# Compact retention state with per-head matmuls, query rope moved later, and retuned interleaving of background work and PSUM tags

A Trainium2 kernel in Tile, reviewed for correctness before it was run.

## The reference

~~~python
import jax
import jax.numpy as jnp
from jax import lax
import numpy as np
D_MODEL = 1024
BATCH = 1
SEQ = 1024
DEPTH = 2
CHUNK = 64
Q_BLOCK = 128
EPS = 1e-6
ROPE_THETA = 10000.0
RET_HEADS = 4
RET_HEAD_DIM = 64
RET_WIDTH = RET_HEADS * RET_HEAD_DIM
MLA_HEADS = 8
MLA_NOPE = 64
MLA_ROPE = 32
MLA_V = 64
MLA_WIDTH = MLA_HEADS * MLA_V
MLA_Q_RANK = 256
MLA_KV_RANK = 128
GLA_HEADS = 4
GLA_DK = 32
GLA_DV = 64
GLA_KWIDTH = GLA_HEADS * GLA_DK
GLA_WIDTH = GLA_HEADS * GLA_DV
GLA_GATE_RANK = 16
GLA_TAU = 16.0
MIX_WIDTH = RET_WIDTH + MLA_WIDTH + GLA_WIDTH
RET_SPLIT = (RET_WIDTH, RET_WIDTH, RET_WIDTH, RET_WIDTH)
MLA_SPLIT = (MLA_Q_RANK, MLA_KV_RANK, MLA_ROPE, MLA_WIDTH)
GLA_SPLIT = (GLA_KWIDTH, GLA_KWIDTH, GLA_WIDTH, GLA_GATE_RANK, GLA_WIDTH)
IN_COLS = sum(RET_SPLIT) + sum(MLA_SPLIT) + sum(GLA_SPLIT)
kernel_name = "hybrid_retention_mla_gla_streaming_block"
def rms_norm(x, w=None):
    xf = x.astype(jnp.float32)
    y = xf * lax.rsqrt(jnp.mean(xf * xf, axis=-1, keepdims=True) + EPS)
    if w is not None:
        y = y * w.astype(jnp.float32)
    return y.astype(x.dtype)
def split_cols(t, sizes):
    cuts = [int(s) for s in np.cumsum(sizes)[:-1]]
    return jnp.split(t, cuts, axis=-1)
def to_heads(t, n_heads):
    b, s, _ = t.shape
    return t.reshape(b, s, n_heads, -1)
def rope(x, pos):
    half = x.shape[-1] // 2
    inv = ROPE_THETA ** (-jnp.arange(half, dtype=jnp.float32) / half)
    ang = pos.astype(jnp.float32)[..., None] * inv
    cos = jnp.cos(ang)[:, :, None, :]
    sin = jnp.sin(ang)[:, :, None, :]
    x1 = x[..., :half].astype(jnp.float32)
    x2 = x[..., half:].astype(jnp.float32)
    out = jnp.concatenate([x1 * cos - x2 * sin, x2 * cos + x1 * sin], axis=-1)
    return out.astype(x.dtype)
def chunk_states(u, a):
    u_t = jnp.moveaxis(u, 1, 0)
    a_t = jnp.moveaxis(a, 1, 0)
    def step(s, inp):
        ui, ai = inp
        return ai[..., None] * s + ui, s
    _, s_prev = lax.scan(step, jnp.zeros_like(u_t[0]), (u_t, a_t))
    return jnp.moveaxis(s_prev, 0, 1)
def retention(q, k, v):
    b, s, h, d = q.shape
    dv = v.shape[-1]
    nc = s // CHUNK
    f32 = jnp.float32
    log_gamma = jnp.log1p(-jnp.exp2(-5.0 - jnp.arange(h, dtype=f32)))
    q = q.astype(f32).reshape(b, nc, CHUNK, h, d)
    k = k.astype(f32).reshape(b, nc, CHUNK, h, d) * (d ** -0.5)
    v = v.astype(f32).reshape(b, nc, CHUNK, h, dv)
    idx = jnp.arange(CHUNK, dtype=f32)
    decay = jnp.exp(log_gamma[:, None, None] * jnp.abs(idx[:, None] - idx[None, :]))
    scores = jnp.einsum('bnihd,bnjhd->bnhij', q, k) * decay
    intra = jnp.einsum('bnhij,bnjhe->bnihe', scores, v)
    k_w = jnp.exp((CHUNK - 1.0 - idx)[:, None] * log_gamma[None, :])
    u = jnp.einsum('bnjhd,jh,bnjhe->bnhde', k, k_w, v)
    a = jnp.broadcast_to(jnp.exp(CHUNK * log_gamma)[:, None], (b, nc, h, d))
    s_prev = chunk_states(u, a)
    q_w = jnp.exp((idx + 1.0)[:, None] * log_gamma[None, :])
    inter = jnp.einsum('bnihd,ih,bnhde->bnihe', q, q_w, s_prev)
    return (intra + inter).reshape(b, s, h, dv)
def mla(q_lat, kv_lat, k_rope, q_norm_w, w_uq, kv_norm_w, w_ukv, pos):
    b, s, _ = q_lat.shape
    q = (rms_norm(q_lat, q_norm_w) @ w_uq).reshape(b, s, MLA_HEADS, MLA_NOPE + MLA_ROPE)
    q_nope = q[..., :MLA_NOPE]
    q_pe = rope(q[..., MLA_NOPE:], pos)
    kv = (rms_norm(kv_lat, kv_norm_w) @ w_ukv).reshape(b, s, MLA_HEADS, MLA_NOPE + MLA_V)
    k_nope = kv[..., :MLA_NOPE]
    v = kv[..., MLA_NOPE:]
    k_pe = rope(k_rope[:, :, None, :], pos)[:, :, 0, :]
    scale = (MLA_NOPE + MLA_ROPE) ** -0.5
    key_chunk = jnp.arange(s) // CHUNK
    nb = s // Q_BLOCK
    qn_b = jnp.moveaxis(q_nope.reshape(b, nb, Q_BLOCK, MLA_HEADS, MLA_NOPE), 1, 0)
    qp_b = jnp.moveaxis(q_pe.reshape(b, nb, Q_BLOCK, MLA_HEADS, MLA_ROPE), 1, 0)
    starts = jnp.arange(nb, dtype=jnp.int32) * Q_BLOCK
    def block(args):
        qn, qp, i0 = args
        sc = (jnp.einsum('bqhd,bkhd->bhqk', qn, k_nope)
              + jnp.einsum('bqhd,bkd->bhqk', qp, k_pe)).astype(jnp.float32) * scale
        q_chunk = (i0 + jnp.arange(Q_BLOCK)) // CHUNK
        mask = key_chunk[None, :] <= q_chunk[:, None]
        sc = jnp.where(mask, sc, -jnp.inf)
        p = jax.nn.softmax(sc, axis=-1).astype(v.dtype)
        return jnp.einsum('bhqk,bkhe->bqhe', p, v)
    out = lax.map(block, (qn_b, qp_b, starts))
    return jnp.moveaxis(out, 0, 1).reshape(b, s, MLA_WIDTH)
def gla(q, k, v, g_low, w_g2, b_g2):
    b, s, h, dk = q.shape
    dv = v.shape[-1]
    nc = s // CHUNK
    f32 = jnp.float32
    log_a = jax.nn.log_sigmoid((g_low @ w_g2 + b_g2).astype(f32)) / GLA_TAU
    cum = jnp.cumsum(log_a.reshape(b, nc, CHUNK, h, dk), axis=2)
    q = q.astype(f32).reshape(b, nc, CHUNK, h, dk)
    k = k.astype(f32).reshape(b, nc, CHUNK, h, dk) * (dk ** -0.5)
    v = v.astype(f32).reshape(b, nc, CHUNK, h, dv)
    e_pos = jnp.exp(cum)
    e_neg = jnp.exp(-cum)
    q_pos = q * e_pos
    past = jnp.einsum('bnihd,bnjhd->bnhij', q_pos, k * e_neg)
    fut = jnp.einsum('bnihd,bnjhd->bnhij', q * e_neg, k * e_pos)
    idx = jnp.arange(CHUNK)
    attn = jnp.where(idx[:, None] >= idx[None, :], past, fut)
    intra = jnp.einsum('bnhij,bnjhe->bnihe', attn, v)
    last = cum[:, :, -1]
    u = jnp.einsum('bnjhd,bnjhe->bnhde', k * jnp.exp(last[:, :, None] - cum), v)
    s_prev = chunk_states(u, jnp.exp(last))
    inter = jnp.einsum('bnihd,bnhde->bnihe', q_pos, s_prev)
    return (intra + inter).reshape(b, s, h, dv)
def setup_inputs(seed: int = 0) -> dict:
    key = jax.random.key(seed)
    ks = jax.random.split(key, 16)
    f32 = jnp.float32
    def normal(k, shape, scale):
        return jax.random.normal(k, shape, f32) * scale
    def gain(k, shape):
        return 1.0 + 0.02 * jax.random.normal(k, shape, f32)
    x = normal(ks[0], (BATCH, SEQ, D_MODEL), 1.0)
    c = normal(ks[1], (BATCH, D_MODEL), 1.0)
    offset = jax.random.randint(ks[2], (BATCH, 1), 0, 4096, dtype=jnp.int32)
    positions = offset + jnp.arange(SEQ, dtype=jnp.int32)[None, :]
    norm_w = gain(ks[3], (DEPTH, D_MODEL))
    ada_w = normal(ks[4], (DEPTH, D_MODEL, 3 * D_MODEL), 0.5 * D_MODEL ** -0.5)
    ada_b = normal(ks[5], (DEPTH, 3 * D_MODEL), 0.02)
    w_in = normal(ks[6], (DEPTH, D_MODEL, IN_COLS), D_MODEL ** -0.5)
    mla_q_norm = gain(ks[7], (DEPTH, MLA_Q_RANK))
    w_uq = normal(ks[8], (DEPTH, MLA_Q_RANK, MLA_HEADS * (MLA_NOPE + MLA_ROPE)), MLA_Q_RANK ** -0.5)
    mla_kv_norm = gain(ks[9], (DEPTH, MLA_KV_RANK))
    w_ukv = normal(ks[10], (DEPTH, MLA_KV_RANK, MLA_HEADS * (MLA_NOPE + MLA_V)), MLA_KV_RANK ** -0.5)
    gla_w_g2 = normal(ks[11], (DEPTH, GLA_GATE_RANK, GLA_KWIDTH), GLA_GATE_RANK ** -0.5)
    gla_b_g2 = normal(ks[12], (DEPTH, GLA_KWIDTH), 0.02)
    gla_norm = gain(ks[13], (DEPTH, GLA_DV))
    w_out = normal(ks[14], (DEPTH, MIX_WIDTH, D_MODEL), MIX_WIDTH ** -0.5)
    final_norm = gain(ks[15], (D_MODEL,))
    return {"x": x, "c": c, "positions": positions, "norm_w": norm_w, "ada_w": ada_w,
            "ada_b": ada_b, "w_in": w_in, "mla_q_norm": mla_q_norm, "w_uq": w_uq,
            "mla_kv_norm": mla_kv_norm, "w_ukv": w_ukv, "gla_w_g2": gla_w_g2,
            "gla_b_g2": gla_b_g2, "gla_norm": gla_norm, "w_out": w_out,
            "final_norm": final_norm}
def reference(x, c, positions, norm_w, ada_w, ada_b, w_in, mla_q_norm, w_uq, mla_kv_norm,
              w_ukv, gla_w_g2, gla_b_g2, gla_norm, w_out, final_norm):
    b, s, _ = x.shape
    c_act = jax.nn.silu(c)
    for l in range(DEPTH):
        shift, scale, gate = jnp.split(c_act @ ada_w[l] + ada_b[l], 3, axis=-1)
        h = rms_norm(x, norm_w[l]) * (1.0 + scale[:, None, :]) + shift[:, None, :]
        proj = h @ w_in[l]
        ret_p, mla_p, gla_p = split_cols(proj, (sum(RET_SPLIT), sum(MLA_SPLIT), sum(GLA_SPLIT)))
        rq, rk, rv, rz = split_cols(ret_p, RET_SPLIT)
        r_o = retention(rope(to_heads(rq, RET_HEADS), positions),
                        rope(to_heads(rk, RET_HEADS), positions),
                        to_heads(rv, RET_HEADS))
        r_o = rms_norm(r_o).astype(x.dtype).reshape(b, s, RET_WIDTH)
        mq, mkv, mkr, mz = split_cols(mla_p, MLA_SPLIT)
        m_o = mla(mq, mkv, mkr, mla_q_norm[l], w_uq[l], mla_kv_norm[l], w_ukv[l], positions)
        gq, gk, gv, gg, gz = split_cols(gla_p, GLA_SPLIT)
        g_o = gla(to_heads(gq, GLA_HEADS), to_heads(gk, GLA_HEADS), to_heads(gv, GLA_HEADS),
                  gg, gla_w_g2[l], gla_b_g2[l])
        g_o = rms_norm(g_o, gla_norm[l]).astype(x.dtype).reshape(b, s, GLA_WIDTH)
        mixed = jnp.concatenate([r_o * jax.nn.silu(rz), m_o * jax.nn.silu(mz),
                                 g_o * jax.nn.silu(gz)], axis=-1)
        x = x + gate[:, None, :] * (mixed @ w_out[l])
    return rms_norm(x, final_norm)
_drawn_inputs = setup_inputs
def setup_inputs(seed=0):
    import zlib
    import numpy as np
    out = dict(_drawn_inputs(seed))
    spreads = {}
    factors = {'norm_w': 7.575,
     'ada_b': 2.802,
     'mla_q_norm': 8.0,
     'w_uq': 2.831,
     'mla_kv_norm': 8.0,
     'gla_b_g2': 8.0,
     'gla_norm': 8.0,
     'final_norm': 2.865}
    for name, (base, spread) in spreads.items():
        noise = np.random.default_rng([zlib.crc32(name.encode()), seed]).standard_normal(out[name].shape)
        drawn = base * np.exp(spread * noise) if base else spread * noise
        out[name] = jnp.asarray(drawn.astype(out[name].dtype))
    for name, factor in factors.items():
        out[name] = (out[name] * factor).astype(out[name].dtype)
    return out
~~~

## The kernel before

This version passed the check below.

Parts that the change does not touch are left out, as marked.

~~~python
from collections import deque
from contextlib import ExitStack, nullcontext
import numpy as np
import concourse.bass as bass
from concourse import mybir
F32 = mybir.dt.float32
F32R = mybir.dt.float32r
I32 = mybir.dt.int32
AF = mybir.ActivationFunctionType
ALU = mybir.AluOpType
AX = mybir.AxisListType
S = 1024
D = 1024
DEPTH = 2
KT = D // 128
EPS = 1e-6
RH, RD = 4, 64
MH, NOPE, ROPE, MV = 8, 64, 32, 64
GH, GDK, GDV = 4, 32, 64
CHUNK = 64
ATT_SCALE = float((NOPE + ROPE) ** -0.5)
NEG = -3.0e38
NEG_MASK = -1.0e30
TABLES = "natural_log_exp_and_others"
NS = 30
NP = 18
NSTK = 3
CHUNKS = "efgkno"
FOLLOW = (4, 5, 6, 7)
LAG = 7
SHIFT_PE = 5
MAXW = 1.35
RW = (16, 4)
RQ, RK, RV, RZ = 0, 256, 512, 768
RVW = 304
MQ, MKV, MKR, MZ = 1024, 1280, 1408, 1440
GQ, GK, GV, GG, GZ = 1952, 2080, 2208, 2464, 2480
def _mtiles():
    t = {}
    halves = np.arange(RH)[:, None] * RD + np.arange(32)[None, :]
    for n, o in (("rq", RQ), ("rk", RK)):
        t[n + "1"] = (o + halves).reshape(-1)
        t[n + "2"] = (o + 32 + halves).reshape(-1)
    for i in range(2):
        t[f"rz{i}"] = RZ + 128 * i + np.arange(128)
        t[f"gz{i}"] = GZ + 128 * i + np.arange(128)
        t[f"mq{i}"] = MQ + 128 * i + np.arange(128)
    t["mkv"] = MKV + np.arange(128)
    for i in range(4):
        t[f"mz{i}"] = MZ + 128 * i + np.arange(128)
    t["gq"] = GQ + np.arange(128)
    t["gk"] = GK + np.arange(128)
    return t
MT = _mtiles()
MIDX = {n: i for i, n in enumerate(MT)}
# ... lines 56 to 83 left out
CST, COFF, MSK, INV = _constants()
# ... lines 85 to 91 left out
MROWS = _mask_rows()
def host_layout(x, c, positions, norm_w, ada_w, ada_b, w_in, mla_q_norm, w_uq, mla_kv_norm,
                w_ukv, gla_w_g2, gla_b_g2, gla_norm, w_out, final_norm):
    A = {}
    f = np.float32
    L = DEPTH
# ... lines 98 to 128 left out
VO = {}
# ... lines 130 to 134 left out
class Builder:
    def __init__(self, tc, A, dbg=None):
# ... lines 137 to 139 left out
        self.lab = ""
    def nm(self, b):
        self.n += 1
        return f"{self.lab}{b}_{self.n}"
    def sl(self, shape=(128, 1024), dt=F32, name="s"):
        return self.sp.tile(list(shape), dt, tag="s", name=self.nm(name))
    def pt(self, shape=(128, 512), dt=F32, name="p"):
        return self.pp.tile(list(shape), dt, tag="p", name=self.nm(name))
    def wt(self, tag, shape=(128, 1024)):
        return self.wp.tile(list(shape), F32R, tag=tag, name=self.nm(tag))
    def sm(self, shape, name="sm", dt=F32):
        return self.smp.tile(list(shape), dt, tag=f"sm{int(np.prod(shape[1:]))}", name=self.nm(name))
    def ps(self, tag="mm", shape=(128, 512)):
        return self.psp[tag].tile(list(shape), F32, tag=tag, name=self.nm("ps" + tag))
    def run(self):
        tc, nc = self.tc, self.nc
        with ExitStack() as es:
            pool = lambda n, b, **k: es.enter_context(tc.tile_pool(name=n, bufs=b, **k))
# ... lines 158 to 163 left out
            P = bass.MemoryType.PSUM
# ... lines 165 to 177 left out
    def start(self):
        nc, A = self.nc, self.A
        V, P = nc.vector, nc.gpsimd
        dma = nc.sync.dma_start
        pos = self.pt(dt=I32, name="pos")
        self.vec = self.cp.tile([128, A["vec"].shape[1]], F32, name="vec")
        self.c = self.cp.tile([128, CST.shape[1]], F32, name="cst")
        self.msk = self.cp.tile([128, CHUNK], I32, name="msk")
        self.ones = self.cp.tile([128, 128], F32, name="ones")
        self.eps = self.cp.tile([128, 1], F32, name="eps")
        self.reset = self.cp.tile([128, 4, CHUNK], F32, name="reset")
        self.silc = self.cp.tile([128, KT], F32, name="silc")
        self.silrow = self.cp.tile([128, KT, 128], F32, name="silrow").rearrange("p k j -> p (k j)")
# ... lines 191 to 315 left out
        for n, o, r in (("r", 0, 32), ("m", 32, 16)):
            self.tab[n] = []
            for t in (kk, s):
                d = self.dp.tile([128, S], F32, name=self.nm("tab"))
# ... lines 320 to 382 left out
    def rstd_newton(self, y, ss, d, t):
        V = self.nc.vector
        V.scalar_tensor_tensor(t, ss, d * EPS, t, ALU.add, ALU.mult)
        V.scalar_tensor_tensor(y, t, 1.5, y, ALU.subtract, ALU.mult, reverse0=True)
    def split(self, hi, lo, src, eng=None):
        nc = self.nc
        nc.scalar.copy(hi, src)
# ... lines 390 to 397 left out
    def ahead(self):
        lab = self.lab
        if self.loaded:
# ... lines 401 to 403 left out
            for st, w in tiles:
# ... lines 405 to 410 left out
                with self.tc.issue_after(self.evict.ins) if self.evict else nullcontext():
                    self.split(hi[:, :w], lo[:, :w], st[:, :w])
                self.ready[key].append((hi, lo))
        if self.plan and self.plan[0]:
# ... lines 415 to 417 left out
            for ap in aps:
                w = ap.shape[1]
                if key in self.kept:
                    st = self.sl(name="wst")
                elif w == RVW:
                    st = self.pt((128, w), name="wst")
                else:
                    st = self.wp.tile([128, 1024], F32, tag="wst", name=self.nm("wst"), bufs=2)
                self.nc.sync.dma_start(st[:, :w], ap)
                tiles.append((st, w))
            self.loaded.append((key, tiles))
        self.lab = lab
# ... lines 430 to 453 left out
    def tick(self):
        lab = self.lab
        for t in list(self.tasks):
            t[1] -= 1
            while t in self.tasks and t[1] <= 0:
                self.step(t)
        self.lab = lab
    def step(self, t):
        w = next(t[0], None)
        if w is None:
            self.tasks.remove(t)
        else:
            t[1] += w
    def drain(self, t):
        lab = self.lab
        while t in self.tasks:
            self.step(t)
        self.lab = lab
    def mm3(self, ps, lh, ll, rh, rl, start, stop):
        mm = self.nc.tensor.matmul
        mm(ps, lh, rh, start=start, stop=False)
        mm(ps, lh, rl, start=False, stop=False)
        self.last = mm(ps, ll, rh, start=False, stop=stop)
    def next_chunk(self, at):
        if self.chunks and at in CHUNKS:
            self.ada(*self.chunks.popleft())
    def ada(self, l, ch):
        nc = self.nc
        self.lab = "ada_"
        t = self.sm([128, 8])
        for j in range(4):
            for i in range(2):
                cs = slice(512 * i, 512 * i + 512)
                v = self.gs.tile([128, 512], F32, tag="aw", name=self.nm("aw"), bufs=3)
                nc.sync.dma_start(v, self.A["awc"][6 * l + ch, j][:, cs])
                step = nc.vector.scalar_tensor_tensor(v, v, 1.0, self.silrow[:, cs], ALU.mult, ALU.mult,
                                                      accum_out=t[:, 2 * j + i:2 * j + i + 1])
                self.tc.keep_in_program_order(step)
        nc.vector.tensor_tensor(t[:, 0:4], t[:, 0::2], t[:, 1::2], ALU.add)
        self.ada_out(l, ch, t)
    def ada_out(self, l, ch, ps):
        nc = self.nc
        o = VO["adab"] + 24 * l + 4 * ch
        m = self.mod[l][ch]
        nc.vector.tensor_tensor(m, ps[:, 0:4], self.vec[:, o:o + 4], ALU.add)
        if ch in (2, 3):
            o = VO["normw"] + 8 * l + 4 * (ch - 2)
            nc.vector.scalar_tensor_tensor(m, m, 1.0, self.vec[:, o:o + 4], ALU.add, ALU.mult)
    def modcol(self, l, i):
        return self.mod[l][i // 4][:, i % 4:i % 4 + 1]
    def square(self, k, cs):
        self.lab = "ssq_"
        nc = self.nc
        sq = self.pt((128, cs.stop - cs.start), name="sq")
        nc.scalar.activation(sq, self.x[k][:, cs], AF.Square)
        o = self.ssq.setdefault(cs.start, [])
        if k in (0, KT - 1):
            o.append(sq)
        else:
            nc.vector.tensor_tensor(o[0], o[0], sq, ALU.add)
    def sum_wide(self, out, ss):
        for i, s in enumerate(ss):
            self.nc.tensor.matmul(out, self.ones, s, start=(i == 0), stop=(i == len(ss) - 1))
    def rstd_wide(self, ss, d):
        self.lab = "rstd_"
# ... lines 519 to 522 left out
        return y
    def make_h(self, l, hf, y, ks=range(KT)):
        self.lab = "mkh_"
        nc = self.nc
        ts = []
        def scaled(k):
            ts.append(self.pt(name="ht"))
            nc.vector.scalar_tensor_tensor(ts[-1], self.x[k][:, 512 * hf:512 * hf + 512],
                                           self.modcol(l, 8 + k), y, ALU.mult, ALU.mult)
        scaled(ks[0])
        for i, k in enumerate(ks):
            b, t = self.modcol(l, k), ts[i]
            g = self.sl((128, 2, 512), F32R, "h")
            nc.scalar.activation(g[:, 0, :], t, AF.Identity, bias=b)
            if i + 1 < len(ks):
                scaled(ks[i + 1])
            if l > 0 and i % 2:
                nc.scalar.activation(t, t, AF.Identity, bias=b)
                nc.gpsimd.tensor_tensor(g[:, 1, :], t, g[:, 0, :].bitcast(F32), ALU.subtract)
            else:
                last = nc.vector.scalar_tensor_tensor(g[:, 1, :], t, b, g[:, 0, :].bitcast(F32), ALU.add,
                                                      ALU.subtract)
            self.h[k][hf] = g
# ... lines 546 to 591 left out
    def turn(self, rest, out):
        nc = self.nc
        w = rest.shape[2]
        for hf in range(2):
            yield 22 if hf == 0 else 13
            self.lab = "turn_"
            ps = self.ps()
            for j in range(4):
                nc.tensor.transpose(ps[0:w, 128 * j:128 * j + 128], rest[:, 4 * hf + j, :], self.cst("ident"))
            out.append(self.pt(name="pt"))
            nc.scalar.copy(out[hf][0:w, :], ps[0:w, :])
    def proj_silu(self, l, name):
        z = self.sl(name=name)
        def ev(hf, ps):
            v = z[:, 512 * hf:512 * hf + 512]
            self.evict = self.nc.scalar.copy(v, ps)
            self.silu(v, v, self.pt(name="zt"), self.pt(name="zu"), self.nc.gpsimd)
        self.proj(l, name, ev)
        return z
    def rope(self, x1, x2, tab):
        for hf in range(2):
            hs = slice(512 * hf, 512 * hf + 512)
            self.rope_half(x1[:, hs], x2[:, hs], *[t[:, hs] for t in tab])
    def rope_half(self, x1, x2, co, si, eng=None):
        nc = self.nc
        eng = eng or nc.gpsimd
        a, b = self.pt(name="ra"), self.pt(name="rb")
        eng.tensor_tensor(a, x2, si, ALU.mult)
# ... lines 620 to 622 left out
        nc.vector.tensor_tensor(x2, x2, co, ALU.mult)
        nc.vector.tensor_tensor(x2, x2, b, ALU.add)
    def ret_heads(self, x1, x2):
        nc = self.nc
        out = []
        for a in range(2):
            t = self.sl(name="rh")
            for hh in range(2):
                h = 2 * a + hh
                nc.sync.dma_start(t[64 * hh:64 * hh + 32, :], x1[32 * h:32 * h + 32, :])
                nc.sync.dma_start(t[64 * hh + 32:64 * hh + 64, :], x2[32 * h:32 * h + 32, :])
            out.append(t)
        return out
    def ret_first(self, l, out):
        x = {n: self.sl(name=n) for n in ("rq1", "rq2", "rk1")}
        w = {}
        for hf in range(2):
            for n in x:
                w[n] = self.proj_copy(l, n, out=x[n], halves=(hf,), w=w.get(n))
            if hf == 0:
                self.drain(out)
        return x
    def ret_prep(self, l, tab, x):
        self.rope(x["rq1"], x["rq2"], tab)
        q = self.ret_heads(x["rq1"], x["rq2"])
        x2 = self.proj_copy(l, "rk2")
        self.rope(x["rk1"], x2, tab)
        k = self.ret_heads(x["rk1"], x2)
        return q, k
    def ret_core(self, q, k, v, out):
        nc = self.nc
        mm = nc.tensor.matmul
        qw = self.cst("qw").rearrange("p (a i) -> p a i", a=2)
        dec = self.cst("dec").rearrange("p (h i) -> p h i", h=4)
        o_sg = COFF["sg"][0]
        st = [[self.cp.tile([128, 128], F32, tag=f"rst{i}{a}", name=self.nm("rst")) for a in range(2)]
              for i in range(2)]
        for i in range(2):
            for a in range(2):
                nc.gpsimd.memset(st[i][a], 0.0)
        def scores(t):
            self.lab = "retc_"
            ts = slice(128 * t, 128 * t + 128)
            sx = [self.ps("s", (128, 2, 128)) for _ in range(2)]
            for a in range(2):
                for hh in range(2):
                    r = slice(64 * hh, 64 * hh + 64)
                    mm(sx[hh][:, a, :], k[a][r, ts], q[a][r, ts], start=True, stop=True)
            am = self.pt((128, 4, 128), name="ram")
            for hh in range(2):
                nc.vector.tensor_tensor(am[:, hh::2, :], sx[hh], dec[:, hh::2, :], ALU.mult)
            qs = ks = None
            if t > 0:
                qs = self.pt((128, 2, 128), name="rqs")
                for a in range(2):
                    nc.gpsimd.tensor_tensor(qs[:, a, :], q[a][:, ts], qw[:, a, :], ALU.mult)
            if t < 7:
                kt = self.ps()
                for a in range(2):
                    nc.tensor.transpose(kt[:, 128 * a:128 * a + 128], k[a][:, ts], self.cst("ident"))
                ks = self.pt((128, 256), name="rks")
                nc.vector.tensor_tensor(ks.rearrange("p (h e) -> p h e", h=4),
                                        kt[:, :256].rearrange("p (h e) -> p h e", h=4),
                                        self.cst("kw").unsqueeze(2).to_broadcast([128, 4, 64]), ALU.mult)
            return am, qs, ks
        def values(t, am, qs, ks):
            self.lab = "retc_"
            vt = v[t // 4][:, t % 4, :]
            if t < 7:
                u = self.ps()
                for a in range(2):
                    mm(u[:, 128 * a:128 * a + 128], ks[:, 128 * a:128 * a + 128],
                       vt[:, 128 * a:128 * a + 128], start=True, stop=True)
                for a in range(2):
                    for hh in range(2):
                        r = slice(64 * hh, 64 * hh + 64)
                        src = u[r, 128 * a + 64 * hh:128 * a + 64 * hh + 64]
                        dst = st[(t + 1) % 2][a][r, r]
                        if t == 0:
                            nc.vector.tensor_copy(dst, src)
                        else:
                            nc.vector.scalar_tensor_tensor(dst, st[t % 2][a][r, r],
                                                           self.c[r, o_sg + a:o_sg + a + 1], src,
                                                           ALU.mult, ALU.add)
            o = self.ps("acc")
            for h in range(4):
                mm(o[:, 64 * h:64 * h + 64], am[:, h, :], vt[:, 64 * h:64 * h + 64],
                   start=(h == 0), stop=(t == 0 and h == 3), skip_group_check=True)
            if t > 0:
                for a in range(2):
                    mm(o[:, 128 * a:128 * a + 128], qs[:, a, :], st[t % 2][a], start=False, stop=(a == 1),
                       skip_group_check=True)
            self.head_put(out, t, o)
        nxt = scores(0)
        for t in range(8):
            yield RW[1]
            cur = nxt
            if t < 7:
                nxt = scores(t + 1)
            values(t, *cur)
    def head_put(self, out, t, o):
        if t % 2 == 0:
            out.append(self.pt((128, 2, 256), name="ho"))
        self.nc.scalar.copy(out[-1][:, t % 2, :], o[:, :256])
        if t % 2:
            self.head_norm(out[-1])
    def head_norm(self, o):
        self.lab = "hnorm_"
        nc = self.nc
        v = o.rearrange("p t (h e) -> p (t h) e", e=64)
        sq = self.pt((128, 8, 64), name="hsq")
        nc.scalar.activation(sq, v, AF.Square)
        ss, y, t = self.sm([128, 8]), self.sm([128, 8]), self.sm([128, 8])
        nc.vector.tensor_reduce(ss, sq, AX.X, ALU.add)
        self.rstd(y, ss, 64.0, t)
        nc.gpsimd.tensor_tensor(v, v, y.unsqueeze(2).to_broadcast([128, 8, 64]), ALU.mult)
    def head_out(self, l, o, mixed, ks, w=None):
        nc = self.nc
        for hf in range(2):
            for a in range(2):
                self.lab = "hout_"
                ps = self.ps("acc")
                for tt in range(4):
                    nc.tensor.transpose(ps[:, 128 * tt:128 * tt + 128],
                                        o[2 * hf + tt // 2][:, tt % 2, 128 * a:128 * a + 128], self.cst("ident"))
                m = mixed[ks[a]][:, 512 * hf:512 * hf + 512]
                if w is None:
                    nc.vector.tensor_tensor(m, ps, m, ALU.mult)
                else:
                    nc.vector.scalar_tensor_tensor(m, ps, w, m, ALU.mult, ALU.mult)
                yield 2
        for k in ks:
            nc.sync.dma_start(self.md[l][k], mixed[k])
            mixed[k] = None
    def gla_prep(self, l, q, k, res):
# ... lines 758 to 764 left out
        for z in kp + ka:
            for a in range(2):
                nc.gpsimd.memset(z[64 * a:64 * a + 64, :, 64 - 64 * a:128 - 64 * a], 0.0)
        ea = self.gs.tile([128, 24], F32, tag="gea", name=self.nm("gea"), bufs=1)
        res += [qp, qb, qn, kp, ka, km, kl, ea]
        inv = 1.0 / 16.0
        V, P = nc.vector, nc.gpsimd
        pairs = lambda v: v.rearrange("p (t c j) -> p t c j", c=2, j=CHUNK)
        for hf in range(2):
            yield 4
            self.lab = "glap_"
            hs = slice(512 * hf, 512 * hf + 512)
            ps = self.ps("acc")
            nc.tensor.matmul(ps, wg[0:48, :], self.ptile[hf][0:48, :], start=True, stop=True)
            z, cum, el = self.pt(name="gz"), self.pt(name="gt"), self.pt(name="gel")
            nc.scalar.activation(z, ps, AF.Identity, bias=self.vcol("gb2", l))
# ... lines 781 to 813 left out
    def gla_core(self, qp, qb, qn, kp, ka, km, kl, ea, v, out):
# ... lines 815 to 829 left out
        def scores(t, bds):
# ... lines 831 to 852 left out
            return ks
        def state(t, ks):
            if t == 7:
                return
# ... lines 857 to 862 left out
            if t:
                nc.vector.scalar_tensor_tensor(um, states[-1], ea[:, 16 + t:17 + t], um, ALU.mult, ALU.add)
            states.append(um)
        def values(t):
            self.lab = "glac_"
            vt, a = v[t // 4][:, t % 4, :], at[t % 2]
            o = self.ps("acc")
            for h in range(4):
                mm(o[:, 64 * h:64 * h + 64], a[:, h, :], vt[:, 64 * h:64 * h + 64], start=(h == 0),
                   stop=(t == 0 and h == 3), skip_group_check=True)
            if t:
                mm(o[:, :256], qp[:, 128 * t:128 * t + 128], states[t], start=False, stop=True,
                   skip_group_check=True)
            self.head_put(out, t, o)
        bds = heads(0)
        yield 5
        ks = scores(0, bds)
        bds = heads(1)
        yield 2
        for t in range(8):
            state(t, ks)
            if t < 7:
                ks = scores(t + 1, bds)
            if t < 6:
                bds = heads(t + 2)
            yield 3
            values(t)
    def lat_norm(self, tiles, wname, wi, d, out):
# ... lines 891 to 893 left out
        for hf in range(2):
            hs = slice(512 * hf, 512 * hf + 512)
            ss = self.pt(name="lss")
            nc.scalar.activation(ss, tiles[0][:, hs], AF.Square)
            if len(tiles) == 2:
                s2 = self.pt(name="lsq")
                nc.scalar.activation(s2, tiles[1][:, hs], AF.Square)
                nc.vector.tensor_tensor(ss, ss, s2, ALU.add)
            sums.append([ss])
        yield 5
        for hf in range(2):
            if hf:
                yield 6
            y = self.rstd_wide(sums[hf], d)
            self.lab = "latn_"
            for i, x in enumerate(tiles):
                f = self.pt(name="lf")
                nc.vector.scalar_tensor_tensor(f, x[:, 512 * hf:512 * hf + 512], self.vcol(wname, wi + i), y,
                                               ALU.mult, ALU.mult)
                g = self.sl((128, 2, 512), F32R, "lat")
                self.split(g[:, 0, :], g[:, 1, :], f, nc.vector if hf else nc.gpsimd)
                out[i][hf] = g
    def uq_mtile(self, w, ql, m, hf, ps):
        wh, wl = w
        for k in range(2):
            o = m * 256 + 128 * k
            g = ql[k][hf]
            self.mm3(ps, wh[:, o:o + 128], wl[:, o:o + 128], g[:, 0, :], g[:, 1, :], k == 0, k == 1)
            self.tick()
    def mla_queries(self, l, ql, tab):
        nc = self.nc
        w, wn = self.weight((l, "uq"))
        self.lab = "mq_"
        for hf in range(2):
            x = []
            for i in range(2):
                ps = self.ps("pj")
                self.uq_mtile(w, ql, i, hf, ps)
                x.append(self.pt(name="qx"))
                nc.scalar.copy(x[i], ps)
            self.q_rope(l, x, hf, *tab[hf])
            self.lab = "mq_"
        yield
        self.lab = "mq_"
        for pr in range(4):
            for hf in range(2):
                ps = self.ps("pj")
                self.uq_mtile(wn, ql, pr, hf, ps)
                self.pair_out(self.qn[l], pr, hf, ps)
    def mla_keys(self, l, kvl):
        (wh, wl), = self.weight((l, "ukvk"))
        self.lab = "mk_"
        for pr in range(4):
            for hf in range(2):
                ps = self.ps(("pj", "s")[hf])
                g, cs = kvl[hf], slice(128 * pr, 128 * pr + 128)
                self.mm3(ps, wh[:, cs], wl[:, cs], g[:, 0, :], g[:, 1, :], True, True)
                self.tick()
                self.pair_out(self.kn[l], pr, hf, ps)
        for hf in range(2):
            self.nc.sync.dma_start(self.ld[l][hf], kvl[hf].bitcast(F32))
    def pair_out(self, dram, pr, hf, ps):
        nc = self.nc
        hi, lo = self.pt(dt=F32R, name="ph"), self.pt(dt=F32R, name="pl")
        self.evict = nc.scalar.copy(hi, ps)
        nc.vector.tensor_tensor(lo, ps, hi.bitcast(F32), ALU.subtract)
        for j, t in enumerate((hi, lo)):
            nc.sync.dma_start(dram[j, 128 * pr:128 * pr + 128, 512 * hf:512 * hf + 512], t.bitcast(F32))
    def q_rope(self, l, x, hf, co, si):
        self.lab = "mrope_"
        nc = self.nc
        hs = slice(512 * hf, 512 * hf + 512)
        self.rope_half(*x, co, si, nc.vector)
        for i in range(2):
            hi, lo = self.pt(dt=F32R, name="qrh"), self.pt(dt=F32R, name="qrl")
            nc.vector.tensor_copy(hi, x[i])
            nc.gpsimd.tensor_tensor(lo, x[i], hi.bitcast(F32), ALU.subtract)
            for j, t in enumerate((hi, lo)):
                nc.sync.dma_start(self.qr[l][i, j, :, hs], t.bitcast(F32))
    def k_rope(self, l, tab):
        self.lab = "mrope_"
        nc = self.nc
        r = slice(0, 48)
        for hf in range(2):
            hs, pt, (co, si) = slice(512 * hf, 512 * hf + 512), self.ptile[hf], tab[hf]
            a, b = self.pt(name="ka"), self.pt(name="kb")
            nc.vector.tensor_tensor(b[0:16, :], pt[32:48, :], si[32:48, :], ALU.mult)
            nc.vector.tensor_tensor(b[32:48, :], pt[0:16, :], si[0:16, :], ALU.mult)
            nc.vector.tensor_tensor(a[r, :], pt[r, :], co[r, :], ALU.mult)
            nc.vector.tensor_tensor(a[0:16, :], a[0:16, :], b[0:16, :], ALU.subtract)
            nc.vector.tensor_tensor(a[32:48, :], a[32:48, :], b[32:48, :], ALU.add)
            hi, lo = self.pt(dt=F32R, name="krh"), self.pt(dt=F32R, name="krl")
            nc.vector.tensor_copy(hi[r, :], a[r, :])
            nc.gpsimd.tensor_tensor(lo[r, :], a[r, :], hi[r, :].bitcast(F32), ALU.subtract)
            for o in (0, 32):
                for j, t in enumerate((hi, lo)):
                    nc.sync.dma_start(self.kr[l][j, o // 2:o // 2 + 16, hs], t[o:o + 16, :].bitcast(F32))
    def head_rows(self, l, h, n, j, t):
        dma = self.nc.sync.dma_start
        t = t.bitcast(F32)
        if n == "q":
            dma(t[0:64, :], self.qn[l][j, 64 * h:64 * h + 64, :])
            for i in range(2):
                dma(t[64 + 16 * i:80 + 16 * i, :], self.qr[l][i, j, 16 * h:16 * h + 16, :])
        else:
            dma(t[0:64, :], self.kn[l][j, 64 * h:64 * h + 64, :])
    def mla_stack(self, l, h):
        nc = self.nc
        if h < NSTK:
            st = {n: self.sl(dt=F32R, name="stk" + n) for n in ("qh", "ql", "kh", "kl")}
            for j, n in enumerate(("kh", "kl")):
                nc.sync.dma_start(st[n][64:96, :].bitcast(F32), self.kr[l][j])
# ... lines 1006 to 1034 left out
    def mla_max(self, l):
# ... lines 1036 to 1046 left out
        def close(h, mx):
# ... lines 1048 to 1054 left out
            mr = self.smp.tile([8, 128], F32R, tag="mr", name=self.nm("mr"), bufs=2)
# ... lines 1056 to 1059 left out
        for h in range(MH):
# ... lines 1061 to 1065 left out
            mx = self.smp.tile([128, 8, 2], F32, tag="mx", name=self.nm("mx"), bufs=2)
# ... lines 1067 to 1154 left out
    def mla(self, l, mixed, kvl, after):
# ... lines 1156 to 1161 left out
        for h, hf in self.units:
# ... lines 1163 to 1168 left out
            after(h, hf)
    def out_gran(self, l, mz, hf, ks):
        self.lab = "gran_"
        for k in ks:
# ... lines 1173 to 1180 left out
    order = (0, 1, 6, 7, 2, 3, 4, 5)
    def out_tile(self, l, cs, m, w):
        hf, n = cs.start // 512, cs.stop - cs.start
        ts = slice(cs.start % 512, cs.start % 512 + n)
# ... lines 1185 to 1194 left out
        self.square(m, cs)
    def out_half(self, l, hf, src=None, mz=None):
        for m in range(KT):
            w, = self.weight((l, f"wo{hf}{m}"))
# ... lines 1199 to 1206 left out
    def out_last(self, l):
# ... lines 1208 to 1220 left out
        self.after_out = self.task(self.out_norm(l, b))
    def out_norm(self, l, cs):
        nc = self.nc
        ssq = self.ssq.pop(cs.start)
        if l + 1 < DEPTH:
            nc.vector.tensor_tensor(ssq[0], ssq[0], ssq[1], ALU.add)
            yield 3 if cs.start else 12
            y = self.rstd_wide(ssq[:1], D)
            yield 6
            hf = cs.start // 512
            with self.tc.high_priority(), self.tc.manual_schedule(engines={mybir.EngineType.DVE}):
                self.make_h(l + 1, hf, y)
# ... lines 1233 to 1235 left out
            return
        n = cs.stop - cs.start
        yield 5
        self.lab = "rstd_"
# ... lines 1240 to 1246 left out
        for k in range(0, KT, w):
            yield 4
            o = self.pt((128, w, n), name="fo")
            for j in range(w):
                nc.vector.scalar_tensor_tensor(o[:, j, :], self.x[k + j][:, cs], self.vcol("fin", k + j), y,
                                               ALU.mult, ALU.mult)
            nc.sync.dma_start(self.A["out"][k:k + w, :, cs].rearrange("k p c -> p k c"), o)
    def body(self):
        nc, A = self.nc, self.A
        dram = lambda shape, n: [self.dp.tile(shape, F32, name=f"{n}{l}") for l in range(DEPTH)]
        self.mod = [[self.cp.tile([128, 4], F32, name=f"mod{l}{c}") for c in range(6)] for l in range(DEPTH)]
        self.xd = self.dp.tile([KT, 128, S], F32, name="xd")
# ... lines 1259 to 1262 left out
        self.qn = dram([2, 512, S], "qn")
        self.kn = dram([2, 512, S], "kn")
        self.mxd = dram([MH, 1, S], "mxd")
        self.mrows = self.dp.tile([2, 9, S], F32, name="mrows")
        self.nmx = self.nbank = 0
        self.banks = ("pj",)
        self.tasks, self.ready, self.loaded, self.plan = [], {}, deque(), self.make_plan()
        self.chunks, self.evict, self.ssq = deque(), None, {}
        self.kept = {(DEPTH - 1, f"wo1{m}") for m in (0, 1, 2, 6, 7)}
        with self.tc.manual_schedule():
            self.start()
        nc.sync.dma_start(self.c[:, 128:], A["cst"][:, 128:])
        nc.sync.dma_start(self.msk, A["msk"])
        nc.sync.dma_start(self.mrows, A["mrows"])
        with self.tc.manual_schedule(engines={mybir.EngineType.PE}):
            for l in range(DEPTH):
                self.layer(l, A["xT"] if l == 0 else self.xd)
    def layer(self, l, src):
        nc = self.nc
        self.chunks.extend([(l, 4), (l, 5)] + ([(l + 1, i) for i in (0, 2, 1, 3)] if l + 1 < DEPTH else []))
        mixed = [None] * 8
        self.maxp = ("mm", "acc", "s")
        if l > 0:
            self.banks = ("pj", "s", "acc")
            self.rx = self.ret_first(l, self.after_out)
        self.banks = ("pj", "s")
        rq, rk = self.ret_prep(l, self.load_tab("r"), self.rx)
        self.next_chunk("a")
        mkv = self.proj_copy(l, "mkv")
        self.next_chunk("b")
        kvl, ql, ro, go, gargs = [[None, None]], [[None, None], [None, None]], [], [], []
        lat = self.task(self.lat_norm([mkv], "kvn", l, 128, kvl))
        mq = [self.proj_copy(l, f"mq{i}") for i in range(2)]
        self.drain(lat)
        kvl = kvl[0]
        self.next_chunk("c")
        lat = self.task(self.lat_norm(mq, "qn", 2 * l, 256, ql))
        rest, self.ptile = self.pt((128, 8, RVW - 256), name="rest"), []
        turn = self.task(self.turn(rest, self.ptile))
        rv = self.proj_v(l, "rv", RVW, rest)
        self.drain(lat)
        self.next_chunk("d")
        tab = self.load_tab("m")
        tab = [[t[:, 512 * hf:512 * hf + 512] for t in tab] for hf in range(2)]
        self.mla_keys(l, kvl)
        self.banks = ("pj",)
        core = self.task(self.ret_core(rq, rk, rv, ro), RW[0])
        self.drain(turn)
        self.k_rope(l, tab)
        gq = self.proj_halves(l, "gq")
        self.next_chunk("e")
        queries = self.mla_queries(l, ql, tab)
        next(queries)
        mixed[0] = self.proj_silu(l, "rz0")
        self.next_chunk("f")
        next(queries, None)
        mixed[1] = self.proj_silu(l, "rz1")
        self.drain(core)
        self.next_chunk("g")
        big = self.task(self.mla_max(l), 8)
        hout = self.task(self.head_out(l, ro, mixed, (0, 1)))
        gk = self.proj_halves(l, "gk", float(GDK ** -0.5))
        self.drain(hout)
        self.next_chunk("h")
        prep = self.task(self.gla_prep(l, gq, gk, gargs))
        gv = self.proj_v(l, "gv")
        self.drain(prep)
        self.next_chunk("i")
        self.maxp = ("mm", "acc")
        core = self.task(self.gla_core(*gargs, gv, go))
        for i in range(2):
            mixed[6 + i] = self.proj_silu(l, f"gz{i}")
            self.next_chunk("jk"[i])
        mz = [self.proj_silu(l, "mz0")]
        self.drain(core)
        self.next_chunk("l")
        hout = self.task(self.head_out(l, go, mixed, (6, 7), self.vcol("gln", l)))
        mz.append(self.proj_silu(l, "mz1"))
        self.drain(hout)
        self.next_chunk("m")
        self.stk = []
        self.mla_stack(l, 0)
        kvl = [self.sl((128, 2, 512), F32R, "lat") for _ in range(2)]
        for hf in range(2):
            nc.sync.dma_start(kvl[hf].bitcast(F32), self.ld[l][hf])
        mz.append(self.proj_silu(l, "mz2"))
        first = self.task(self.mla_first(), 6)
        mz.append(self.proj_silu(l, "mz3"))
        self.drain(first)
        self.ukv, = self.weight((l, "ukvv"))
        for h in range(1, NSTK):
            self.mla_stack(l, h)
        self.drain(big)
        self.gran = [[None, None] for _ in range(KT)]
        def after(h, hf):
            if h + NSTK < MH and hf == 1:
                self.mla_stack(l, h + NSTK)
            if (h, hf) == (5, 1):
                self.plan.popleft()
                self.ahead()
            if (h, hf) == (7, 0):
                self.ahead()
            ks = {(3, 1): (0, 1), (4, 1): (6, 7), (5, 1): (2, 3), (6, 0): (4,), (7, 0): (5,)}.get((h, hf), ())
            self.out_gran(l, mz, 0, ks)
        self.mla(l, mz, kvl, after)
        self.x = []
        self.h = [[None, None] for _ in range(KT)]
        self.banks = ("pj", "s")
        self.out_half(l, 0, src, mz)
        halves = [slice(512 * hf, 512 * hf + 512) for hf in range(2)]
        norm = self.task(self.out_norm(l, halves[0]))
        if l + 1 < DEPTH:
            self.out_half(l, 1)
            self.drain(norm)
            self.after_out = self.task(self.out_norm(l, halves[1]))
        else:
            self.out_last(l)
            self.drain(self.after_out)
def kernel(**inputs):
    import concourse.bacc as bacc
    import concourse.tile as tile
    from concourse.bass_utils import run_bass_kernel_spmd
    arrays = host_layout(**{k: np.asarray(v) for k, v in inputs.items()})
    nc = bacc.Bacc("TRN2", target_bir_lowering=False, num_devices=1)
    A = {n: nc.dram_tensor(n, a.shape, mybir.dt.from_np(a.dtype), kind="ExternalInput").ap()
         for n, a in arrays.items()}
    A["out"] = nc.dram_tensor("out_0_dram", (KT, 128, S), F32, kind="ExternalOutput").ap()
    with tile.TileContext(nc, schedule_with_timeline_sim=True) as tc:
        Builder(tc, A).run()
    r = run_bass_kernel_spmd(nc, [arrays], core_ids=[0])
# ... lines 1393 to 1395 left out
~~~

## The change

The retention state drops its zero-padded 128×128 block diagonals and becomes one `[128, 2, 64]` tile per parity. Each head's update lands on its own 64 partitions, so the decay step takes two full-height vector operations and the memsets go away. The query rope moves behind the generator's yield, so the `rz0` projection can start before it. The ada chunks, the task weights and the PSUM tags of the max pass are retuned to keep PE and DVE evenly loaded.

~~~diff
--- before.py
+++ after.py
@@ -24,14 +24,14 @@
 TABLES = "natural_log_exp_and_others"
 NS = 30
 NP = 18
 NSTK = 3
-CHUNKS = "efgkno"
+CHUNKS = "ccgkno"
 FOLLOW = (4, 5, 6, 7)
 LAG = 7
 SHIFT_PE = 5
-MAXW = 1.35
-RW = (16, 4)
+MAXW = 1.15
+RW = (18, 6)
 RQ, RK, RV, RZ = 0, 256, 512, 768
 RVW = 304
 MQ, MKV, MKR, MZ = 1024, 1280, 1408, 1440
 GQ, GK, GV, GG, GZ = 1952, 2080, 2208, 2464, 2480
@@ -474,9 +474,9 @@
         mm(ps, lh, rh, start=start, stop=False)
         mm(ps, lh, rl, start=False, stop=False)
         self.last = mm(ps, ll, rh, start=False, stop=stop)
     def next_chunk(self, at):
-        if self.chunks and at in CHUNKS:
+        for _ in range(min(len(self.chunks), CHUNKS.count(at))):
             self.ada(*self.chunks.popleft())
     def ada(self, l, ch):
         nc = self.nc
         self.lab = "ada_"
@@ -654,13 +654,9 @@
         mm = nc.tensor.matmul
         qw = self.cst("qw").rearrange("p (a i) -> p a i", a=2)
         dec = self.cst("dec").rearrange("p (h i) -> p h i", h=4)
         o_sg = COFF["sg"][0]
-        st = [[self.cp.tile([128, 128], F32, tag=f"rst{i}{a}", name=self.nm("rst")) for a in range(2)]
-              for i in range(2)]
-        for i in range(2):
-            for a in range(2):
-                nc.gpsimd.memset(st[i][a], 0.0)
+        st = [self.cp.tile([128, 2, 64], F32, tag=f"rst{i}", name=self.nm("rst")) for i in range(2)]
         def scores(t):
             self.lab = "retc_"
             ts = slice(128 * t, 128 * t + 128)
             sx = [self.ps("s", (128, 2, 128)) for _ in range(2)]
@@ -689,30 +685,29 @@
             self.lab = "retc_"
             vt = v[t // 4][:, t % 4, :]
             if t < 7:
                 u = self.ps()
-                for a in range(2):
-                    mm(u[:, 128 * a:128 * a + 128], ks[:, 128 * a:128 * a + 128],
-                       vt[:, 128 * a:128 * a + 128], start=True, stop=True)
-                for a in range(2):
-                    for hh in range(2):
-                        r = slice(64 * hh, 64 * hh + 64)
-                        src = u[r, 128 * a + 64 * hh:128 * a + 64 * hh + 64]
-                        dst = st[(t + 1) % 2][a][r, r]
-                        if t == 0:
-                            nc.vector.tensor_copy(dst, src)
-                        else:
-                            nc.vector.scalar_tensor_tensor(dst, st[t % 2][a][r, r],
-                                                           self.c[r, o_sg + a:o_sg + a + 1], src,
-                                                           ALU.mult, ALU.add)
+                u = u[:, :128].rearrange("p (a e) -> p a e", a=2)
+                for h in range(4):
+                    cs = slice(64 * h, 64 * h + 64)
+                    mm(u[64 * (h % 2):64 * (h % 2) + 64, h // 2, :], ks[:, cs], vt[:, cs], start=True, stop=True)
+                new = st[(t + 1) % 2]
+                if t == 0:
+                    nc.vector.tensor_copy(new, u)
+                else:
+                    for a in range(2):
+                        nc.vector.scalar_tensor_tensor(new[:, a, :], st[t % 2][:, a, :],
+                                                       self.c[:, o_sg + a:o_sg + a + 1], u[:, a, :],
+                                                       ALU.mult, ALU.add)
             o = self.ps("acc")
             for h in range(4):
                 mm(o[:, 64 * h:64 * h + 64], am[:, h, :], vt[:, 64 * h:64 * h + 64],
                    start=(h == 0), stop=(t == 0 and h == 3), skip_group_check=True)
             if t > 0:
-                for a in range(2):
-                    mm(o[:, 128 * a:128 * a + 128], qs[:, a, :], st[t % 2][a], start=False, stop=(a == 1),
-                       skip_group_check=True)
+                for h in range(4):
+                    r = slice(64 * (h % 2), 64 * (h % 2) + 64)
+                    mm(o[:, 64 * h:64 * h + 64], qs[r, h // 2, :], st[t % 2][r, h // 2, :], start=False,
+                       stop=(h == 3), skip_group_check=True)
             self.head_put(out, t, o)
         nxt = scores(0)
         for t in range(8):
             yield RW[1]
@@ -923,18 +918,18 @@
     def mla_queries(self, l, ql, tab):
         nc = self.nc
         w, wn = self.weight((l, "uq"))
         self.lab = "mq_"
+        x = [[], []]
         for hf in range(2):
-            x = []
             for i in range(2):
                 ps = self.ps("pj")
                 self.uq_mtile(w, ql, i, hf, ps)
-                x.append(self.pt(name="qx"))
-                nc.scalar.copy(x[i], ps)
-            self.q_rope(l, x, hf, *tab[hf])
-            self.lab = "mq_"
+                x[hf].append(self.pt(name="qx"))
+                nc.scalar.copy(x[hf][i], ps)
         yield
+        for hf in range(2):
+            self.q_rope(l, x[hf], hf, *tab[hf])
         self.lab = "mq_"
         for pr in range(4):
             for hf in range(2):
                 ps = self.ps("pj")
@@ -1280,9 +1275,9 @@
     def layer(self, l, src):
         nc = self.nc
         self.chunks.extend([(l, 4), (l, 5)] + ([(l + 1, i) for i in (0, 2, 1, 3)] if l + 1 < DEPTH else []))
         mixed = [None] * 8
-        self.maxp = ("mm", "acc", "s")
+        self.maxp = ("mm", "s")
         if l > 0:
             self.banks = ("pj", "s", "acc")
             self.rx = self.ret_first(l, self.after_out)
         self.banks = ("pj", "s")
@@ -1334,8 +1329,9 @@
             mixed[6 + i] = self.proj_silu(l, f"gz{i}")
             self.next_chunk("jk"[i])
         mz = [self.proj_silu(l, "mz0")]
         self.drain(core)
+        self.maxp = ("mm", "s")
         self.next_chunk("l")
         hout = self.task(self.head_out(l, go, mixed, (6, 7), self.vcol("gln", l)))
         mz.append(self.proj_silu(l, "mz1"))
         self.drain(hout)
~~~

## The check

The check is the build for the chip, then a run in the instruction-level simulator with its race detector on. The run must end, and the outputs must be finite and agree with the reference within bounds. The ways it can end:

A. it passes
B. a data race: two accesses to the same memory (SBUF, PSUM or DRAM) that nothing orders, a PSUM bank conflict among them
C. a semaphore race: a wait that different increments can meet, or an increment or clear that is not ordered with a wait and can change what the wait sees
D. deadlock or hang: instructions wait on each other for ever, whether the build finds the cycle, the simulator stops, or the run times out
E. NaN or inf turns up in an output or on the way
F. wrong values: finite, but they differ from the reference by more than the check allows
G. a read of memory that was never written or still holds another tile's data, or an access out of bounds
H. the build refuses the kernel: no space, an operand or instruction that the hardware rules do not allow, or a check of the builder such as low-precision accumulation
I. the chip stops the program with an error

## The review, before the run

**Retention update.** `mm(u[64 * (h % 2):..., h // 2, :], ks[:, cs], vt[:, cs], start=True, stop=True)` has K=128, M=64, N=64. Head h lands on partitions 64·(h%2) and columns 64·(h//2). Head 2's start clears written-bits over head 0's columns, but the data stays and nothing accumulates there later. The old pair of starts in one bank did the same. All 128×128 elements of `u` are written before DVE reads them.

**State initialisation.** At t=0, `tensor_copy(new, u)` fills all of `st[1]`. At t=1, `st[1]` is read and `st[0]` is fully written. `st[0]` is never read before that, because the inter-chunk matmuls are under `if t > 0`. Dropping the memsets is therefore safe. `self.c[:, o_sg + a:...]` holds the same per-partition decay that the old row slices read. Each DVE operation has one PSUM input.

**Inter-chunk product.** `qs[r, h // 2, :]` against `st[t % 2][r, h // 2, :]` has K=64, with both operands starting at partition 0 or 64. It contracts exactly the nonzero block of the old matrix. The `am` matmuls set the bits on all 256 columns, so `start=False` adds.

**Least trusted place.** These four matmuls alternate between row tiles 0 and 64, and all write the single bank of `o`. The Trainium skill's PSUM page says different row tiles must not write one bank at the same time. `scores` keeps them apart with `sx[hh]`.

Here the columns are disjoint and PE is in program order. The tensor-engine page says matmuls complete in order, though their execution can overlap. Tile tracks same-bank pairs within a tensor, and no cross-engine access is left unordered. A detector that models row groups, without a wait from Tile, would report a conflict here. This is the main risk.

**"p" slots (18).** Four `qx` tiles now live across `rz0`. Taking `gq` as two half tiles, the worst point is `scores(6)` inside a core step:
- `ptile` 2, `gq` 2, `qx` 4
- `ho` 3
- current `am`/`qs`/`ks` 3, next 3

That is 17. With `RW = (18, 6)` the core should be near t=3 there, so about 16. In `q_rope`, `ra`/`rb` are added while only one set of core tiles is held, which gives about 16.

**"s" slots (30).** At `rz0` the holders are:
- `h` 16
- retention q/k 4
- `rv` 2
- `ql` 4
- the rope table 2, if it uses this tag
- `mixed[0]` 1

That is 29, or 30 if `gq` is one wide tile. Slots are granted in code order, so a live count within the limit leaves no cycle. The margin is thin and part of the allocation code is not shown.

**Order through DRAM.** `self.qr` is now written after the yield, but `big = self.task(self.mla_max(l), 8)` is still created after `next(queries, None)`. Tile therefore sees the writes before the reads. `tab` stays referenced until then.

**Chunks.** Layer 0 still issues six chunks: c, c, g, k, n, o. `(0,4)` and `(0,5)` simply come earlier, and the other four keep their places. Layer 1 issues its two at c. All come before their use in the out phase or `make_h`. `min(len(self.chunks), CHUNKS.count(at))` cannot pop an empty deque.

**PSUM tags.** `ret_core` is drained before the max task starts, so its two simultaneous "s" tiles do not compete with it. During `gla_core`, `maxp` remains `("mm", "acc")`. It becomes `("mm", "s")` only after `self.drain(core)`. The retention code shown holds no PSUM tile across a yield.

**Semaphores.** Tile generates all of them. `RW` and `MAXW` move the interleaving, and the consumer of the retention core's output is still behind a `drain`.

**Numerics.** The same fp32 products are formed, and only zero terms are removed.

Chances: A 64%, B 19%, C 1%, D 7%, E 1%, F 3%, G 1%, H 3%, I 1%.

Forecast: A

## The result

The version failed with a data race.

~~~text
PsumBankConflict: PSUM bank conflict (core 0): PE WRITE(retc_psacc_329_1655) and the earlier PE WRITE(retc_psacc_329_1655) both use PSUM bank 7, partitions 0-31, and nothing orders them: the earlier instruction is PE instruction #739 and engine PE is only synchronized with PE instructions through #702. PSUM collision: two Tensor Engine matmuls from different row tiles (stationary operands at SBUF partitions 0 and 64, tiling mode 64x128) write the same PSUM bank quadrant (partitions 0-127 and 0-127) without ordering. The PE array runs different row tiles of one tiling mode concurrently; on trn2 this is NRT error 1004 (PSUM_COLLISION) at 4 or more fp32 columns per matmul and silently wrong sums at 1-2 columns. Order the two with a semaphore wait, or put them on different banks. (neuron-cc's scheduler fences such pairs, in a pass concourse does not run; Tile serializes the accesses to each PSUM bank.)
Prior Instruction I-1660 :  PE Matmult wait:S[Pool_49]>=31 out=[dt.float32@retc_psacc_329_1655_set:[[512, 128], [1, 64]]] in=[dt.float32@mq_rst_295_1531_set:[[128, 64], [1, 64]], dt.float32@retc_rqs_310_1582_set:[[256, 64], [1, 128]]] start_tensor_calc=False stop_tensor_calc=False tile_size=(64, 128) tile_position=(0, 0) 
Current Instruction I-1661 :  PE Matmult out=[dt.float32@retc_psacc_329_1655_set+64:[[512, 128], [1, 64]]] in=[dt.float32@mq_rst_295_1531_set+8192:[[128, 64], [1, 64]], dt.float32@retc_rqs_310_1582_set+16384:[[256, 64], [1, 128]]] start_tensor_calc=False stop_tensor_calc=False tile_size=(64, 128) tile_position=(64, 0) 
~~~

## The repair

A later version passed the same check. Against the failing version:

~~~diff
--- before.py
+++ after.py
@@ -649,19 +649,23 @@
         self.rope(x["rk1"], x2, tab)
         k = self.ret_heads(x["rk1"], x2)
         return q, k
     def ret_core(self, q, k, v, out):
         nc = self.nc
         mm = nc.tensor.matmul
         qw = self.cst("qw").rearrange("p (a i) -> p a i", a=2)
         dec = self.cst("dec").rearrange("p (h i) -> p h i", h=4)
         o_sg = COFF["sg"][0]
-        st = [self.cp.tile([128, 2, 64], F32, tag=f"rst{i}", name=self.nm("rst")) for i in range(2)]
+        st = [[self.cp.tile([128, 128], F32, tag=f"rst{i}{a}", name=self.nm("rst")) for a in range(2)]
+              for i in range(2)]
+        for i in range(2):
+            for a in range(2):
+                nc.gpsimd.memset(st[i][a], 0.0)
         def scores(t):
             self.lab = "retc_"
             ts = slice(128 * t, 128 * t + 128)
             sx = [self.ps("s", (128, 2, 128)) for _ in range(2)]
             for a in range(2):
                 for hh in range(2):
                     r = slice(64 * hh, 64 * hh + 64)
                     mm(sx[hh][:, a, :], k[a][r, ts], q[a][r, ts], start=True, stop=True)
             am = self.pt((128, 4, 128), name="ram")
@@ -680,39 +684,40 @@
                 nc.vector.tensor_tensor(ks.rearrange("p (h e) -> p h e", h=4),
                                         kt[:, :256].rearrange("p (h e) -> p h e", h=4),
                                         self.cst("kw").unsqueeze(2).to_broadcast([128, 4, 64]), ALU.mult)
             return am, qs, ks
         def values(t, am, qs, ks):
             self.lab = "retc_"
             vt = v[t // 4][:, t % 4, :]
             if t < 7:
                 u = self.ps()
-                u = u[:, :128].rearrange("p (a e) -> p a e", a=2)
-                for h in range(4):
-                    cs = slice(64 * h, 64 * h + 64)
-                    mm(u[64 * (h % 2):64 * (h % 2) + 64, h // 2, :], ks[:, cs], vt[:, cs], start=True, stop=True)
-                new = st[(t + 1) % 2]
-                if t == 0:
-                    nc.vector.tensor_copy(new, u)
-                else:
-                    for a in range(2):
-                        nc.vector.scalar_tensor_tensor(new[:, a, :], st[t % 2][:, a, :],
-                                                       self.c[:, o_sg + a:o_sg + a + 1], u[:, a, :],
-                                                       ALU.mult, ALU.add)
+                for a in range(2):
+                    mm(u[:, 128 * a:128 * a + 128], ks[:, 128 * a:128 * a + 128],
+                       vt[:, 128 * a:128 * a + 128], start=True, stop=True)
+                for a in range(2):
+                    for hh in range(2):
+                        r = slice(64 * hh, 64 * hh + 64)
+                        src = u[r, 128 * a + 64 * hh:128 * a + 64 * hh + 64]
+                        dst = st[(t + 1) % 2][a][r, r]
+                        if t == 0:
+                            nc.vector.tensor_copy(dst, src)
+                        else:
+                            nc.vector.scalar_tensor_tensor(dst, st[t % 2][a][r, r],
+                                                           self.c[r, o_sg + a:o_sg + a + 1], src,
+                                                           ALU.mult, ALU.add)
             o = self.ps("acc")
             for h in range(4):
                 mm(o[:, 64 * h:64 * h + 64], am[:, h, :], vt[:, 64 * h:64 * h + 64],
                    start=(h == 0), stop=(t == 0 and h == 3), skip_group_check=True)
             if t > 0:
-                for h in range(4):
-                    r = slice(64 * (h % 2), 64 * (h % 2) + 64)
-                    mm(o[:, 64 * h:64 * h + 64], qs[r, h // 2, :], st[t % 2][r, h // 2, :], start=False,
-                       stop=(h == 3), skip_group_check=True)
+                for a in range(2):
+                    mm(o[:, 128 * a:128 * a + 128], qs[:, a, :], st[t % 2][a], start=False, stop=(a == 1),
+                       skip_group_check=True)
             self.head_put(out, t, o)
         nxt = scores(0)
         for t in range(8):
             yield RW[1]
             cur = nxt
             if t < 7:
                 nxt = scores(t + 1)
             values(t, *cur)
     def head_put(self, out, t, o):
~~~

## Which parts matter

Each of these was run through the same check:

- only the part of the repair at lines 689 to 700 (from `u = u[:, :128].rearrange("p (a e) -> p a e", a=2)`) of the failing version: was refused by the build ("IndexError: slice (Some(0), Some(64), None) for dimension 0 is out of range [0, 2] for [2, 64] /   line 459, in tick: self.step(t) /   line 462, in step: w = next(t[0], None)")
- only the part of the repair at lines 706 to 709 (from `for h in range(4):`) of the failing version: was refused by the build ("AssertionError: matmul contraction dimension (K) mismatch: lhsT has 128, rhs has 2 /   line 459, in tick: self.step(t) /   line 462, in step: w = next(t[0], None)")
- the repair without its part at lines 658 to 658 (from `st = [self.cp.tile([128, 2, 64], F32, tag=f"rst{i}", name=self.nm("rst`) of the failing version: was refused by the build ("IndexError: slice (Some(0), Some(64), None) for dimension 0 is out of range [0, 2] for [2, 64] /   line 459, in tick: self.step(t) /   line 462, in step: w = next(t[0], None)")

## Why

The fault is in the inter-chunk product of `values`:

```
for h in range(4):
    r = slice(64 * (h % 2), 64 * (h % 2) + 64)
    mm(o[:, 64 * h:64 * h + 64], qs[r, h // 2, :], st[t % 2][r, h // 2, :], start=False,
       stop=(h == 3), skip_group_check=True)
```

`r` is partitions 0-63 for even `h` and 64-127 for odd `h`. Each matmul therefore contracts K=64 on half the rows of the array, and the row tile is set by where the operands start. The four matmuls alternate between row tiles 0, 64, 0, 64. All write `o`, one "acc" tile in one PSUM bank. M is 128, so each write covers all four partition quadrants.

The printed instructions match heads 0 and 1 of one such group:
- I-1660 writes `retc_psacc_329_1655_set` at offset 0, with `tile_position=(0, 0)`.
- I-1661 writes at `+64`, which is `64 * h` for h=1, with `tile_position=(64, 0)`.
- Its operand offsets are `+8192` in a tensor with 128 elements per row and `+16384` in one with 256. Both come to partition 64.

The columns are disjoint, but the rule goes by bank and quadrant, not by address. The PE array runs different row tiles of one tiling mode concurrently, so issue order on PE does not separate the two writes. I-1661 prints no wait. The tool puts the earlier write at PE instruction #739 and PE's synchronisation with itself only through #702. Hence the conflict on bank 7.

The old code had no such pair. Its state was a zero-padded 128×128 block diagonal, and `qs[:, a, :]` against `st[t % 2][a]` contracted all 128 partitions. The `scores` function does use row tiles 0 and 64, but it sends them to separate tiles, `sx[hh]`.

In the repair, the lines that remove the fault are the two full-height matmuls, `mm(o[:, 128 * a:128 * a + 128], qs[:, a, :], st[t % 2][a], ...)`. They need the padded state. That state needs the `[128, 128]` tiles, the memsets that zero the off-diagonal blocks, and the update that fills only `st[...][a][r, r]`.

This is a cure and does not merely silence the check. With one row tile there is nothing to overlap, and the zero blocks add nothing to the sums.

The runs of single parts do not isolate a line. Each was refused by the build over shapes, for example "matmul contraction dimension (K) mismatch: lhsT has 128, rhs has 2". They show that the restored update and the restored product each need the restored state tiles. The tool's message is what points at the inter-chunk matmuls.

The compact update into `u` goes back with that layout. Its matmuls contract K=128, so no two of them differ in row tile; even and odd heads differ in output partitions, that is in column tiles. The PSUM page lets column tiles share a bank on disjoint partitions. They stand earlier in `values`, and the report does not name them.

The changes to `CHUNKS`, `MAXW`, `RW`, `next_chunk`, `maxp` and `mla_queries` have nothing to do with the fault. The repair leaves them as they are, and that version passed.

The compact state might be kept by giving odd and even heads different banks, as `scores` does, with `head_put` reading both and a `start=True` on the first matmul into each bank (not run). Issuing heads 0, 2, 1, 3 would still leave one change of row tile inside the bank.

Two things are not settled. One is why Tile left this pair unordered although the message says it serializes the accesses to each bank. The other is whether the version had a further fault behind this first one.

## On a chip

Yes: the Trainium skill's page "PSUM — Partial Sum Buffer" records as measured that two TensorE writes from different row tiles of one tiling mode into one bank and quadrant raise error 1004 at four or more fp32 columns per matmul. These matmuls write 64 columns each, and the tool's message names the same error. This version was not run on a chip.

## The review in hindsight

The review named the cause and chose another letter. It picked out the four alternating matmuls, stated the row-tile rule, saw that `scores` avoids it with `sx[hh]`, and called this "the main risk". It then gave B 19% and forecast A.

The step that went wrong is "Here the columns are disjoint and PE is in program order", followed by "Tile tracks same-bank pairs within a tensor, and no cross-engine access is left unordered." Disjoint columns do not matter under a rule that goes by bank and quadrant. In-order issue and completion do not stop two row tiles from overlapping, which the review itself granted: "though their execution can overlap". A statement about cross-engine accesses says nothing of two writes by the same engine. That Tile would place a wait between them was assumed.

The code was enough to see the hazard: K=64 operands starting at partitions 0 and 64, a single `o = self.ps("acc")`, and no data dependency between the four matmuls. What it does not show is whether Tile would order them. The nearby `sx[hh]` and the full-height product being replaced both kept row tiles out of a shared bank.

The report does not contradict what the review found on the update into `u` and the dropped memsets, and the retuned constants stayed in the version that passed.

## What to carry to other kernels

When a change cuts a matmul's contraction from 128 partitions to a slice, work out the row tile from where the operands start, and list which matmuls of different row tiles write the same PSUM bank and quadrant. Within one tiling mode, disjoint columns and program order on PE do not make such a pair safe. Consider separate banks, each with its own first `start=True`, a semaphore wait, or a full-height contraction with zero padding, and do not count on Tile to order the pair.
